# A change to a kernel

A Trainium2 kernel in raw Bass. Each change is traced through the code before it is run; then its result is given, and at the end why.

## The inputs

From the reference program:

~~~python
D_MODEL = 1024
BATCH = 1
SEQ = 1024
DEPTH = 1
CHUNK = 64
NORM_EPS = 1e-6
ROPE_THETA = 500000.0
HEAD_DIM = 64
ATT_HEADS = (D_MODEL // 2) // HEAD_DIM
ATT_KV_HEADS = ATT_HEADS // 4
Q_PER_KV = ATT_HEADS // ATT_KV_HEADS
ATT_ROT_DIM = HEAD_DIM // 4
IDX_HEADS = 8
IDX_DIM = 32
IDX_ROT_DIM = IDX_DIM // 4
TOPK_MAX = 256
Q_BLOCK = 128
ATT_WIDTH = ATT_HEADS * HEAD_DIM
MLSTM_HEAD_DIM = 128
MLSTM_HEADS = (D_MODEL // 2) // MLSTM_HEAD_DIM
MLSTM_WIDTH = MLSTM_HEADS * MLSTM_HEAD_DIM
CONV_WIDTH = 4
MIX_WIDTH = ATT_WIDTH + MLSTM_WIDTH
PROJ_SIZES = (
    ATT_WIDTH,
    ATT_KV_HEADS * HEAD_DIM,
    ATT_KV_HEADS * HEAD_DIM,
    IDX_HEADS * IDX_DIM,
    IDX_DIM,
    IDX_HEADS,
    MLSTM_WIDTH,
    MLSTM_WIDTH,
    MLSTM_WIDTH,
    MLSTM_HEADS,
    MLSTM_HEADS,
    MLSTM_WIDTH,
)
PROJ_WIDTH = sum(PROJ_SIZES)
N_EXPERTS = 32
TOP_K = 4
EXPERT_DIM = D_MODEL
SWIGLU_ALPHA = 1.702
SWIGLU_LIMIT = 7.0
EXPERT_BLOCK = 128
_drawn_inputs = setup_inputs
def setup_inputs(seed: int = 0) -> dict:
    key = jax.random.key(seed)
    ks = jax.random.split(key, 20)
    def nrm(k, shape, scale):
        return jax.random.normal(k, shape, jnp.float32) * scale
    return {
        'x': nrm(ks[0], (BATCH, SEQ, D_MODEL), 1.0),
        'mix_norm_w': 1.0 + nrm(ks[1], (DEPTH, D_MODEL), 0.02),
        'w_in': nrm(ks[2], (DEPTH, D_MODEL, PROJ_WIDTH), D_MODEL ** -0.5),
        'conv_w': nrm(ks[3], (DEPTH, CONV_WIDTH, 2 * MLSTM_WIDTH), CONV_WIDTH ** -0.5),
        'conv_b': nrm(ks[4], (DEPTH, 2 * MLSTM_WIDTH), 0.02),
        'igate_b': nrm(ks[5], (DEPTH, MLSTM_HEADS), 0.1),
        'fgate_b': 3.0 + nrm(ks[6], (DEPTH, MLSTM_HEADS), 0.5),
        'mlstm_norm_w': 1.0 + nrm(ks[7], (DEPTH, MLSTM_WIDTH), 0.02),
        'w_out': nrm(ks[8], (DEPTH, MIX_WIDTH, D_MODEL), MIX_WIDTH ** -0.5),
        'ffn_norm_w': 1.0 + nrm(ks[9], (DEPTH, D_MODEL), 0.02),
        'router_w': nrm(ks[10], (DEPTH, D_MODEL, N_EXPERTS), D_MODEL ** -0.5),
        'router_b': nrm(ks[11], (DEPTH, N_EXPERTS), 0.01),
        'w_gate_up': nrm(ks[12], (DEPTH, N_EXPERTS, D_MODEL, 2 * EXPERT_DIM), D_MODEL ** -0.5),
        'b_gate_up': nrm(ks[13], (DEPTH, N_EXPERTS, 2 * EXPERT_DIM), 0.02),
        'w_down': nrm(ks[14], (DEPTH, N_EXPERTS, EXPERT_DIM, D_MODEL), EXPERT_DIM ** -0.5),
        'b_down': nrm(ks[15], (DEPTH, N_EXPERTS, D_MODEL), 0.02),
        'final_norm_w': 1.0 + nrm(ks[16], (D_MODEL,), 0.02),
    }
def setup_inputs(seed=0):
    import zlib
    import numpy as np
    out = dict(_drawn_inputs(seed))
    spreads = {}
    factors = {'igate_b': 8.0, 'b_gate_up': 5.338, 'b_down': 6.181, 'final_norm_w': 2.856}
    for name, (base, spread) in spreads.items():
        noise = np.random.default_rng([zlib.crc32(name.encode()), seed]).standard_normal(out[name].shape)
        drawn = base * np.exp(spread * noise) if base else spread * noise
        out[name] = jnp.asarray(drawn.astype(out[name].dtype))
    for name, factor in factors.items():
        out[name] = (out[name] * factor).astype(out[name].dtype)
    return out
~~~

## The kernel

This version passes the check below. Parts that the changes do not touch are left out, as marked.

~~~python
from contextlib import ExitStack
import numpy as np
import concourse.bass as bass
from concourse import mybir
F32 = mybir.dt.float32
F32R = mybir.dt.float32r
I32 = mybir.dt.int32
U32 = mybir.dt.uint32
ALU = mybir.AluOpType
ACT = mybir.ActivationFunctionType
AX = mybir.AxisListType
P = 128
T = 1024
D = 1024
# ... lines 15 to 26 left out
E, TOP = 32, 4
# ... lines 28 to 33 left out
LARGE = 16
MAIN, OVER = P, P // 4
GROUPS = P // OVER
NLMAX = E
ROW_S, ROW_L, ROW_X = 0, LARGE, 2 * LARGE
ROW_O = ROW_X + NLMAX + 2
NROWS = ROW_O + LARGE + 2
# ... lines 41 to 113 left out
DEST_STEPS = 50
BE_STEPS = 10
# ... lines 116 to 118 left out
        self.eng, self.sem, self.n = eng, sem, 0
# ... lines 120 to 126 left out
class Semaphores:
    def __init__(self, sem):
# ... lines 129 to 131 left out
        self.ld_wn = sem("ld_wn")
# ... lines 133 to 175 left out
        self.st_mo0 = sem("st_mo0")
        self.st_mo1 = sem("st_mo1")
        self.a_lt = sem("a_lt")
        self.g_conv = sem("g_conv")
        self.a_silu = sem("a_silu")
        self.ld_mo0 = sem("ld_mo0")
        self.ld_mo1 = sem("ld_mo1")
        self.g_m1 = sem("g_m1")
        self.p_s1 = sem("p_s1")
        self.a_s1 = sem("a_s1")
        self.g_w = sem("g_w")
        self.p_nd = sem("p_nd")
        self.a_nd = sem("a_nd")
        self.a_dec = sem("a_dec")
        self.p_in = sem("p_in")
        self.a_in = sem("a_in")
        self.g_n = sem("g_n")
        self.p_up = sem("p_up")
        self.a_up = sem("a_up")
        self.g_st = sem("g_st")
        self.a_abs = sem("a_abs")
        self.g_h = sem("g_h")
        self.a_sq = sem("a_sq")
        self.g_rs = sem("g_rs")
        self.a_mt = sem("a_mt")
        self.a_hn = sem("a_hn")
        self.p_m3 = sem("p_m3")
        self.g_mix = sem("g_mix")
        self.p_s = sem("p_s")
        self.v_msk = sem("v_msk")
        self.v_nm = sem("v_nm")
        self.a_exp = sem("a_exp")
        self.p_pt = sem("p_pt")
        self.a_pt = sem("a_pt")
        self.p_pv = sem("p_pv")
        self.v_rs = sem("v_rs")
        self.v_arow = sem("v_arow")
        self.a_at = sem("a_at")
        self.a_qkhi = sem("a_qkhi")
        self.p_fold = sem("p_fold")
        self.v_qklo = sem("v_qklo")
        self.g_wolo = sem("g_wolo")
        self.ld_wo = sem("ld_wo")
        self.a_mxhi = sem("a_mxhi")
        self.v_mxlo = sem("v_mxlo")
        self.p_out = sem("p_out")
        self.v_x2 = sem("v_x2")
        self.st_x0 = sem("st_x0")
        self.st_x1 = sem("st_x1")
        self.v_h2 = sem("v_h2")
        self.st_h0 = sem("st_h0")
        self.st_h1 = sem("st_h1")
        self.p_h2t = sem("p_h2t")
        self.a_h2t = sem("a_h2t")
        self.p_lg = sem("p_lg")
        self.v_lg = sem("v_lg")
        self.ld_rw = sem("ld_rw")
        self.v_route = sem("v_route")
        self.a_gexp = sem("a_gexp")
        self.p_rank = sem("p_rank")
# ... lines 236 to 241 stand in the diff
        self.v_be = sem("v_be")
        self.a_hot = sem("a_hot")
        self.v_idx = sem("v_idx")
        self.ld_g = [sem("ld_g%d" % k) for k in range(RING)]
        self.e_hi = sem("e_hi")
        self.e_lo = sem("e_lo")
        self.p_pc = sem("p_pc")
        self.e_sel = sem("e_sel")
        self.e_act = sem("e_act")
        self.e_sg = sem("e_sg")
        self.p_eat = sem("p_eat")
        self.e_ah = sem("e_ah")
        self.e_al = sem("e_al")
        self.e_y = sem("e_y")
        self.st_y = sem("st_y")
        self.g_cur = sem("g_cur")
        self.g_turn = sem("g_turn")
        self.ld_xg = sem("ld_xg")
        self.p_xt = sem("p_xt")
        self.e_xh = sem("e_xh")
        self.e_xl = sem("e_xl")
        self.ld_xo = sem("ld_xo")
        self.p_xo = sem("p_xo")
        self.e_yo = sem("e_yo")
        self.e_over = sem("e_over")
        self.e_xoh = sem("e_xoh")
        self.e_sgo = sem("e_sgo")
        self.p_ao = sem("p_ao")
        self.e_aoh = sem("e_aoh")
        self.st_yo = sem("st_yo")
        self.ld_x3 = [sem("ld_x3%d" % t) for t in range(2)]
        self.s_turn = sem("s_turn")
        self.st_o = sem("st_o")
def build(nc, I, out):
    def scratch(name, shape, dt):
        return nc.dram_tensor(name, shape, dt, kind="Internal").ap()
    with ExitStack() as ctx:
        base = nc.sbuf_base
        base += -base % 64
        limit = nc.sbuf_usable_end
        used = {}
        def at(name, offset, shape, dt=F32):
            n = 4 * int(np.prod(shape[1:]))
            assert base + offset + n <= limit, (name, offset, n, limit - base)
            used[name] = (offset, offset + n)
            return nc.alloc_sbuf_tensor_at(name, shape, dt, offset=base + offset)
        def sem(name):
            return ctx.enter_context(nc.semaphore(name))
        KB = 1024
        cst = at("cst", 0, [P, CW])
        small0 = 4 * CW + (-4 * CW) % 64
        cols = at("cols", small0, [P, COLS])
        o = small0 + 4 * COLS
        R0 = o
        def const(name, p0=0, p1=None, c0=0, c1=None):
            a, rows, w = CONST[name]
            return cst[p0:rows if p1 is None else p1, a + c0:a + (w if c1 is None else c1)]
        ident = const("ident")
        seen = cst[:, CONST["seen"][0]:CONST["seen"][0] + 2 * P]
        taken = [0]
# ... lines 302 to 411 left out
        F_ = R0
# ... lines 413 to 420 left out
        idxo = at("idxo", F_ + 99 * KB, [P, NROWS - ROW_O], I32)
        wgo = at("wgo", F_ + 99 * KB + 128, [P, NROWS - ROW_O])
        repo = at("repo", F_ + 99 * KB + 256, [P, NROWS - ROW_O])
        ath = at("ath", F_ + 100 * KB, [P, KC, P], F32R)
        atl = at("atl", F_ + 104 * KB, [P, KC, P], F32R)
        xg = at("xg", F_ + 112 * KB, [P, D])
# ... lines 427 to 439 left out
        wn3 = at("wn3", F_ + 175 * KB, [P, D])
        K0 = F_ + 180 * KB
        idx = at("idx", K0, [P, NROWS], I32)
# ... lines 443 to 445 left out
        bei = at("bei", K0 + 1536, [P, NROWS], I32)
# ... lines 447 to 451 left out
        gcur, gcuro, scur, scuro = [at(n_, K0 + 3840 + 32 * k_, [P, 1], I32) for k_, n_ in enumerate(
            ("gcur", "gcuro", "scur", "scuro"))]
# ... lines 454 to 478 left out
        h2_d = scratch("h2_d", (T + MAIN + OVER, D), F32)
        be_d = scratch("be_d", (NROWS, 1), I32)
        gu_w = I["w_gate_up"].rearrange("o e (c p) n -> (o e) p c n", p=P)
        dn_w = I["w_down"].rearrange("o e (c p) n -> (o e) p c n", p=P)
# ... lines 483 to 489 left out
        w_in = I["w_in"].rearrange("o (c p) n -> p (o c) n", p=P)
# ... lines 491 to 495 left out
        class Unit:
            def __init__(self, loop, a, b, kind):
                self.loop, self.a, self.b, self.kind = loop, a, b, kind
            def nth(self, per, k):
                return self.loop * (self.a * per) + (self.b * per + k)
# ... lines 501 to 507 left out
        XBANK = {"L": 6, "S": 2, "X": 2}
        XNEXT = {"L": 1, "S": 0, "X": 0}
        @block.sync
        def _(sp):
            for t in range(NT):
                if t >= XBUF:
                    sp.wait_ge(s.v_xn, t - XBUF + 1)
                sp.dma_start(xt[:, t % XBUF, :], I["x"][0, t * P:(t + 1) * P, :]).then_inc(ld_xt[t % XBUF], 16)
                if t == 0:
                    sp.dma_start(wnb[:], I["mix_norm_w"][0:1, :].to_broadcast([P, D])).then_inc(s.ld_wn, 16)
                if t == 1:
                    sp.dma_start(cst[:], I["c_const"]).then_inc(s.ld_const, 16)
# ... lines 520 to 523 left out
            sp.dma_start(igb[0:MH, :], I["igate_b"].rearrange("o h -> h o")).then_inc(s.ld_gate, 16)
            sp.dma_start(fgb[0:MH, :], I["fgate_b"].rearrange("o h -> h o")).then_inc(s.ld_gate, 16)
            sp.dma_start(carry[0:MH, :], I["c_carry"]).then_inc(s.ld_gate, 16)
            sp.dma_start(rope_i[:], I["c_rope_i"]).then_inc(s.ld_rope, 16)
            with nc.allow_non_contiguous_dma(reason="small columns"):
                for f in range(8):
                    for k in range(CONV):
                        sp.dma_start(convw[:, f, k:k + 1], I["conv_w"][0, k, f * P:(f + 1) * P].unsqueeze(1)).then_inc(s.ld_small, 16)
                    sp.dma_start(convb[:, f:f + 1], I["conv_b"][0, f * P:(f + 1) * P].unsqueeze(1)).then_inc(s.ld_small, 16)
                for h in range(MH):
                    sp.dma_start(mnw[:, h:h + 1], I["mlstm_norm_w"][0, h * P:(h + 1) * P].unsqueeze(1)).then_inc(s.ld_small, 16)
            for f in range(2, NFT):
# ... lines 536 to 538 left out
                if f == 5:
                    sp.wait_ge(s.a_relu, 48)
                    sp.wait_ge(s.p_is, 48)
                    sp.dma_start(rope_q[:], I["c_rope_q"]).then_inc(s.ld_rope, 16)
# ... lines 543 to 545 left out
            sp.wait_ge(st_mo[0], 32)
            sp.wait_ge(st_mo[1], 32)
            sp.wait_ge(s.p_ft, NFT)
            for c in range(NT):
                if c >= 2:
                    sp.wait_ge(s.g_mix, c - 1)
                sp.dma_start(m_o[:, c % 2, :, :], mo_d[:, :, c * P:(c + 1) * P].rearrange("h p t -> p h t")).then_inc(
                    (s.ld_mo0, s.ld_mo1)[c % 2], 16)
            sp.wait_ge(s.g_mix, NT)
            sp.wait_ge(s.p_up, NT)
            for c in range(KC):
                if c < 4:
                    for k in range(KVH):
                        sp.dma_start(wo_raw[c][HD * k:HD * k + HD, :],
                                     I["w_out"][0, HD * (4 * k + c):HD * (4 * k + c) + HD, :]).then_inc(s.ld_wo, 16)
                else:
                    sp.dma_start(wo_raw[c][:], I["w_out"][0, c * P:(c + 1) * P, :]).then_inc(s.ld_wo, 16)
            sp.wait_ge(s.a_at, NT)
            sp.dma_start(wn2[:], I["ffn_norm_w"][0:1, :].to_broadcast([P, D])).then_inc(s.ld_wn, 16)
            sp.dma_start(rw[:], I["router_w"].rearrange("o (c p) n -> p (o c) n", p=P)).then_inc(s.ld_rw, 16)
            sp.dma_start(rb[:], I["router_b"][0:1, :].to_broadcast([P, E])).then_inc(s.ld_rw, 16)
            for t in range(NT + 1):
                if t < NT:
                    if t >= 2:
                        sp.wait_ge(s.v_x2, t - 1)
                    sp.dma_start(xr[:, t % 2, :], I["x"][0, t * P:(t + 1) * P, :]).then_inc(ld_x[t % 2], 16)
                if t >= 1:
                    rows = slice((t - 1) * P, t * P)
                    sp.wait_ge(s.v_x2, t)
                    sp.dma_start(x2_d[rows, :], x2[:, (t - 1) % 2, :]).then_inc(st_x[(t - 1) % 2], 16)
                    sp.wait_ge(s.v_h2, t)
                    sp.dma_start(h2_d[rows, :], h2[:, (t - 1) % 2, :]).then_inc(st_h[(t - 1) % 2], 16)
            sp.dma_start(slots[:], I["c_slots"]).then_inc(s.ld_bias, 16)
            for h in range(2):
                rows = slice(E * h, E * h + E)
                sp.dma_start(braw[rows, 0:2 * D], I["b_gate_up"][0, :, :]).then_inc(s.ld_bias, 16)
                sp.dma_start(braw[rows, 2 * D:3 * D], I["b_down"][0, :, :]).then_inc(s.ld_bias, 16)
            sp.wait_ge(s.v_dest, SORTED_STEPS)
            sp.dma_start(be_d[0:E, :].rearrange("r o -> o r"), bei[0:1, 0:E]).then_inc(s.st_be, 16)
            sp.wait_ge(s.st_be, 16)
            def load(u, m, e):
                before = u.kind if m >= RING else {"L": "S", "S": "L", "X": "X"}[u.kind]
                if before == "L":
                    sp.wait_ge(s.p_pc, u.nth(PIECES, m + 1))
                else:
                    sp.wait_ge(s.e_lo, u.nth(PIECES, m + 1))
                slot = m % RING
                if m < 8:
                    c0, k0 = D * (m // 2 % 2) + 512 * (m // 4), 4 * (m % 2)
                    src = gu_w[bass.ds(e, 1), :, k0:k0 + 4, c0:c0 + 512].rearrange("o p c n -> (o p) c n")
                    sp.dma_start(gu_piece(e_raw, slot), src).then_inc(s.ld_g[slot], 16)
                else:
                    k0 = 2 * (m - 8)
                    src = dn_w[bass.ds(e, 1), :, k0:k0 + 2, :].rearrange("o p c n -> (o p) c n")
                    sp.dma_start(dn_piece(e_raw, slot), src).then_inc(s.ld_g[slot], 16)
            def loads(u, here, after, following):
                for m in range(3, PIECES):
                    load(u, m, here)
                for m in range(3):
                    load(Unit(u.loop, u.a, u.b + 1, after), m, following)
# ... lines 606 to 625 stand in the diff
                loads(Unit(j, 1, 2 * LARGE, "X"), ex, "X", en)
            last = Unit(nl, 1, 2 * LARGE, "X")
            sp.wait_ge(s.st_yo, 16 * LARGE + 16)
            for done, value in ((s.e_lo, last.nth(PIECES, RING + 2)), (s.e_hi, last.nth(PIECES, 3)),
                                (s.p_pc, last.nth(PIECES, RING)), (s.st_y, last.nth(16, 16))):
                sp.wait_ge(done, value)
                sp.sem_inc(s.s_turn, 1)
            for h in range(2):
                for t in range(NT // 2 * h, NT // 2 * (h + 1)):
                    sp.dma_start(x3[:, t, :], x2_d[t * P:(t + 1) * P, :]).then_inc(s.ld_x3[h], 16)
            for t in range(NT):
                sp.wait_ge(s.v_rcp, 2 * NT + 2 * t + 2)
                sp.dma_start(out[0, t * P:(t + 1) * P, :], ot[:, t, :]).then_inc(s.st_o, 16)
            sp.wait_ge(s.st_o, 16 * NT)
        landed = [sum(16 * len(fts[g]) for g in range(f % 2, f + 1, 2)) for f in range(NFT)]
        @block.gpsimd
        def _(gp):
            conv = Steps(gp, s.g_conv)
            def convolve(n):
                f, step = n // CONV_STEPS, n % CONV_STEPS
                if step == 0:
                    gp.wait_ge(s.a_ev, FT_MQK + f + 1)
                    if f >= 1:
                        gp.wait_ge(s.a_silu, f)
                    conv(nc.gpsimd.tensor_scalar(ctmp[:], mqk[:, f, 4:4 + T], convw[:, f, 3:4], convb[:, f:f + 1], ALU.mult, ALU.add))
                elif step % 2 == 1:
                    k = step // 2
                    conv(nc.gpsimd.tensor_scalar(cmul[:], mqk[:, f, 1 + k:1 + k + T], convw[:, f, k:k + 1], 1.0, ALU.mult, ALU.mult))
                    conv.done()
                else:
                    conv(nc.gpsimd.tensor_tensor(ctmp[:], ctmp[:], cmul[:], ALU.add))
                    conv.done()
            nc.gpsimd.memset(mss, 1.0).then_inc(s.g_stack, 1)
            for f in range(NFT):
                gp.wait_ge(s.a_whi, f + 1)
                if f >= 2:
                    gp.wait_ge(s.p_ft, f - 1)
                nc.gpsimd.tensor_tensor(w_lo[:, f % 2, :, :], w_raw[:, f % 2, :, :],
                                        w_hi[:, f % 2, :, :].bitcast(F32), ALU.subtract).then_inc(s.g_wlo, 1)
                if f == 3:
                    nc.gpsimd.memset(stack[:], 0.0).then_inc(s.g_stack, 1)
                if f == FT_MQK:
                    gp.wait_ge(s.v_score, 6 * 9)
                    gp.wait_ge(s.v_gate, 12)
                    gp.wait_ge(s.p_iwt, 1)
                    gp.wait_ge(s.p_mcol, 1)
                    nc.gpsimd.memset(mqk[:, :, 0:4], 0.0).then_inc(s.g_zero, 1)
                    gp.wait_ge(s.v_ra, 3)
                    nc.gpsimd.memset(mvtok[:, :, :, MD:MD + 1], 1.0).then_inc(s.g_zero, 1)
                if FT_Q + 2 <= f <= FT_K + 2:
                    j = f - 2 - FT_Q
                    ft = qt[:, j, :] if j < 4 else kt[:]
                    gp.wait_ge(s.ld_rope, 32)
                    gp.wait_ge(s.a_rq, j + 1)
                    nc.gpsimd.tensor_tensor(qtmp[:], qtmp[:], rope_q[:, 1, :], ALU.mult).then_inc(s.g_rq, 1)
                    nc.gpsimd.tensor_tensor(ft, ft, rope_q[:, 0, :], ALU.mult).then_inc(s.g_rq, 1)
                    gp.wait_ge(s.g_rq, 3 * j + 2)
                    nc.gpsimd.tensor_tensor(ft, ft, qtmp[:], ALU.add).then_inc(s.g_rq, 1)
                if f == FT_MQK + 2:
                    gp.wait_ge(s.g_rq, 15)
# ... lines 686 to 702 left out
            def m_quotient(c):
# ... lines 704 to 711 left out
                nc.gpsimd.tensor_tensor(m_h[:], m_n[:, :, 0:MD], mrd.unsqueeze(2).to_broadcast([P, MH, MD]), ALU.mult).then_inc(s.g_h, 1)
# ... lines 713 to 740 left out
                    m_sum(c)
                    m_state(c)
            gp.wait_ge(s.ld_wo, 16 * (KC + 4))
            for c in range(KC):
                nc.gpsimd.tensor_copy(wo_hi[:, c, :], wo_raw[c][:]).then_inc(s.g_wolo, 1)
                gp.wait_ge(s.g_wolo, 2 * c + 1)
                nc.gpsimd.tensor_tensor(wo_lo[c][:], wo_raw[c][:], wo_hi[:, c, :].bitcast(F32), ALU.subtract).then_inc(s.g_wolo, 1)
            nc.gpsimd.dma_start(x2_d[T:T + MAIN + OVER, :], I["x"][0, 0:MAIN + OVER, :]).then_inc(s.st_y, 16)
            nc.gpsimd.dma_start(h2_d[T:T + MAIN + OVER, :], I["x"][0, 0:MAIN + OVER, :]).then_inc(s.st_yo, 16)
            gp.wait_ge(s.g_wolo, 2 * KC)
            gp.wait_ge(s.p_lg, NT)
            nc.gpsimd.memset(bias[2 * E:P, :].bitcast(F32), 0.0).then_inc(s.g_bias, 1)
            gp.wait_ge(s.v_x2, NT)
            gp.wait_ge(s.g_bias, 1)
            nc.gpsimd.memset(fresh[:], 1.0).then_inc(s.g_bias, 1)
            gp.wait_ge(s.g_bias, 2)
            nc.gpsimd.memset(fresh[:, :, 0:1], 0.0).then_inc(s.g_bias, 1)
            gp.wait_ge(s.g_bias, 3)
            nc.gpsimd.tensor_tensor(earlier[:], const("before"), const("ones"), ALU.subtract).then_inc(s.g_bias, 1)
            gp.wait_ge(s.g_bias, 4)
            nc.gpsimd.tensor_copy(every[:], const("ones")).then_inc(s.g_bias, 1)
            for k in range(2):
                gp.wait_ge(st_x[k], 16 * NT // 2)
                gp.wait_ge(st_h[k], 16 * NT // 2)
            def gather(u, col, cur):
                gp.wait_ge(s.p_xt, u.nth(1, 0))
                gp.sem_inc(s.g_turn, 1)
                nc.gpsimd.tensor_copy(gcur[:], idx[:, bass.ds(col, 1)]).then_inc(s.g_cur, 1)
                gp.wait_ge(s.g_cur, cur)
                gp.sem_inc(s.g_turn, 1)
                nc.gpsimd.indirect_dma_start(xg[:], None, h2_d[:, :],
                                             bass.IndirectOffsetOnAxis(ap=gcur[:], axis=0)).then_inc(s.ld_xg, 16)
            def gather_over(v, col, cur):
                gp.wait_ge(s.p_xo, v.nth(1, 0))
                gp.sem_inc(s.g_turn, 1)
                nc.gpsimd.tensor_copy(gcuro[0:OVER, :], idx[0:OVER, bass.ds(col, 1)]).then_inc(s.g_cur, 1)
                gp.wait_ge(s.g_cur, cur)
                gp.sem_inc(s.g_turn, 1)
                nc.gpsimd.indirect_dma_start(xgo[0:OVER, :], None, h2_d[:, :],
                                             bass.IndirectOffsetOnAxis(ap=gcuro[0:OVER, :], axis=0)).then_inc(s.ld_xo, 16)
            def scatter(u, col, cur):
                gp.wait_ge(s.st_y, u.nth(16, 16))
                gp.sem_inc(s.g_turn, 1)
                nc.gpsimd.tensor_copy(scur[:], idx[:, bass.ds(col, 1)]).then_inc(s.g_cur, 1)
                gp.wait_ge(s.g_cur, cur)
                gp.wait_ge(s.e_y, u.nth(1, 2))
                gp.sem_inc(s.g_turn, 1)
                nc.gpsimd.indirect_dma_start(x2_d[:, :], bass.IndirectOffsetOnAxis(ap=scur[:], axis=0),
                                             ym[:], None, compute_op=ALU.add).then_inc(s.st_y, 16)
            x2_quarters = x2_d.rearrange("r (b n) -> (r b) n", b=GROUPS)
            def scatter_over(u, v, col, cur):
                gp.wait_ge(s.st_yo, v.nth(16, 16))
                gp.sem_inc(s.g_turn, 1)
                nc.gpsimd.tensor_copy(scuro[:], idxo[:, bass.ds(col, 1)]).then_inc(s.g_cur, 1)
                gp.wait_ge(s.g_cur, cur)
                gp.wait_ge(s.e_yo, v.nth(1, 2))
                gp.wait_ge(s.st_y, u.nth(16, 32))
                gp.sem_inc(s.g_turn, 1)
                nc.gpsimd.indirect_dma_start(x2_quarters, bass.IndirectOffsetOnAxis(ap=scuro[:], axis=0),
                                             yo[:], None, compute_op=ALU.add).then_inc(s.st_yo, 16)
            gp.wait_ge(s.v_dest, DEST_STEPS)
# ... lines 802 to 815 stand in the diff
                gather(Unit(i, 2, 2, "S"), i + ROW_L + 1, i * 6 + 4)
                gather_over(Unit(i, 1, 1, "S"), i + ROW_O + 1, i * 6 + 5)
                scatter(large, i + ROW_L, i * 6 + 6)
                scatter_over(large, Unit(i, 1, 0, "L"), i, i * 6 + 7)
                gather(Unit(i, 2, 3, "L"), i + ROW_S + 1, i * 6 + 8)
                gp.wait_ge(s.st_yo, Unit(i, 1, 0, "L").nth(16, 32))
                scatter(small, i + ROW_S, i * 6 + 9)
            gp.wait_ge(s.ld_xg, 16 * (2 * LARGE + 2))
            with gp.Fori(0, nl) as j:
                gather(Unit(j, 1, 2 * LARGE + 1, "X"), j + ROW_X + 1, j * 2 + 6 * LARGE + 4)
                scatter(Unit(j, 1, 2 * LARGE, "X"), j + ROW_X, j * 2 + 6 * LARGE + 5)
            last = Unit(nl, 1, 2 * LARGE, "X")
            gp.wait_ge(s.ld_xo, 16 * LARGE + 16)
            gp.wait_ge(s.ld_xg, last.nth(16, 32))
        @block.scalar
        def _(act):
            act.wait_ge(s.g_stack, 1)
            nc.scalar.activation(rstd[:, 0:MH], mss, ACT.Sqrt, bias=EPS, scale=1.0 / D)
            def ht_hi_of(t):
                act.wait_ge(s.p_ht, t + 1)
                nc.scalar.activation(ht_hi[:, :, t * P:(t + 1) * P],
                                     pair(2 * (t % 2)).rearrange("p (c n) -> p c n", c=KC), ACT.Copy).then_inc(s.a_hthi, 1)
            def hi(f):
                act.wait_ge(ld_w[f % 2], landed[f])
                if f >= 2:
                    act.wait_ge(s.p_ft, f - 1)
                nc.scalar.activation(w_hi[:, f % 2, :, :], w_raw[:, f % 2, :, :], ACT.Copy).then_inc(s.a_whi, 1)
            for t in range(NT):
                act.wait_ge(ld_xt[t % XBUF], 16 * (t // XBUF + 1))
                if t >= XBUF:
                    act.wait_ge(s.p_ht, t - XBUF + 1)
                nc.scalar.activation(xn[:, t % XBUF, :], xt[:, t % XBUF, :], ACT.Square, accum_out=ss[:, t:t + 1]).then_inc(s.a_square, 1)
                act.wait_ge(s.a_square, t + 1)
                nc.scalar.activation(rstd[:, t:t + 1], ss[:, t:t + 1], ACT.Sqrt, bias=EPS, scale=1.0 / D).then_inc(s.a_root, 1)
                if t >= 1:
                    ht_hi_of(t - 1)
                if t in (4, 6):
                    hi(t // 2 - 2)
            ht_hi_of(NT - 1)
            def evacuate(f):
                act.wait_ge(s.p_ft, f + 1)
                src = pair(4 + 2 * (f % 2))
                if f < FT_IK:
                    nc.scalar.activation(iqt[:, f, :], src, ACT.Copy).then_inc(s.a_ev, 1)
                elif f == FT_IK:
                    nc.scalar.activation(ikt[:], src, ACT.Copy).then_inc(s.a_ev, 1)
                elif f == FT_SMALL:
                    nc.scalar.activation(iwt[0:IH, :], src[64:64 + IH, :], ACT.Copy, scale=1.0 / 16.0).then_inc(s.a_ev, 1)
                elif f < FT_K:
                    nc.scalar.activation(qt[:, f - FT_Q, :], src, ACT.Copy).then_inc(s.a_ev, 1)
                elif f == FT_K:
                    nc.scalar.activation(kt[:], src, ACT.Copy).then_inc(s.a_ev, 1)
                elif f == FT_V or FT_MV <= f < FT_MO:
                    if f == FT_V:
                        act.wait_ge(s.g_rq, 15)
                    else:
                        act.wait_ge(s.p_vt, 1 if f < FT_MV + 2 else f - FT_MV)
                    nc.scalar.activation(vtmp[:, f % 2, :], src, ACT.Copy).then_inc(s.a_ev, 1)
                elif f < FT_MV:
                    if f == FT_MQK:
# ... lines 876 to 1111 left out
            def hi(u, m):
                if m >= PIECES:
                    u, m = Unit(u.loop, u.a, u.b + 1, u.kind), m - PIECES
# ... lines 1115 to 1137 left out
            def y_out(u, col):
                act.wait_ge(s.p_pc, u.nth(PIECES, PIECES + RING))
                act.wait_ge(s.st_y, u.nth(16, 16))
                nc.scalar.activation(ym[:], pair(4), ACT.Copy, scale=wgate[:, bass.ds(col, 1)]).then_inc(s.e_y, 1)
            def yo_out(u, v, col):
                act.wait_ge(s.p_pc, u.nth(PIECES, PIECES + RING))
                act.wait_ge(s.st_yo, v.nth(16, 16))
                nc.scalar.activation(yo[:], ps[:, 2, 0:D // GROUPS], ACT.Copy, scale=wgo[:, bass.ds(col, 1)]).then_inc(s.e_yo, 1)
            nl = act.value_load(nbi[0:1, 0:1], min_val=1, max_val=NLMAX)
# ... lines 1147 to 1150 left out
            first = Unit(0, 2, 0, "L")
# ... lines 1152 to 1155 left out
            xo_hi(Unit(0, 1, 0, "L"))
            def act_large(i):
                u, v = Unit(i, 2, 0, "L"), Unit(i, 1, 0, "L")
# ... lines 1159 to 1179 left out
                y_out(u, i + ROW_L)
                yo_out(u, v, i)
            def act_small(u, col, v):
# ... lines 1183 to 1188 left out
                if u.kind == "S":
# ... lines 1190 to 1204 left out
            with act.Fori(0, LARGE) as i:
                act_large(i)
                act_small(Unit(i, 2, 1, "S"), i + ROW_S, Unit(i, 1, 1, "S"))
            with act.Fori(0, nl) as j:
                act_small(Unit(j, 1, 2 * LARGE, "X"), j + ROW_X, None)
# ... lines 1210 to 1219 left out
        def _(pe):
# ... lines 1221 to 1484 left out
            pe.wait_ge(s.v_dest, CHOSEN_STEPS)
            nc.tensor.matmul(ps[:, 7, 0:NT * E], earlier[:], chosen[:].rearrange("p e t -> p t e"), start=True, stop=False,
                             skip_group_check=True)
            pe.wait_ge(s.v_dest, CHOSEN_STEPS + 1)
# ... lines 1489 to 1498 left out
            pe.wait_ge(s.v_dest, DEST_STEPS)
            nl = pe.value_load(nbi[0:1, 0:1], min_val=1, max_val=NLMAX)
# ... lines 1501 to 1507 left out
            def x_transposes(bank):
                for k in range(KC):
                    m = nc.tensor.transpose(pair(bank)[:, k * P:(k + 1) * P], xg[:, k * P:(k + 1) * P], ident)
# ... lines 1511 to 1530 left out
            def gu_step(u, v, p):
                j, g, half, buf = p // 4, p // 2 % 2, p % 2, 1 if u.kind == "S" else 0
# ... lines 1533 to 1539 left out
                if u.kind == "L" and half == 0:
# ... lines 1541 to 1556 left out
            def a_transposes(u, v, j):
# ... lines 1558 to 1561 left out
                if u.kind == "L":
                    pe.wait_ge(s.e_over, v.nth(8, 8 + 4 * j + 4))
                    nc.tensor.transpose(ps[:, 7, P * j:P * j + P], ao[:], ident).then_inc(s.p_ao, 1)
            def dn_step(u, v, p):
# ... lines 1566 to 1571 left out
                if u.kind == "L" and q % 2 == 0:
# ... lines 1573 to 1593 left out
            def unit(u, v):
                for p in range(8):
                    gu_step(u, v, p)
                    if u.kind == "L" and p == 2:
                        pe.wait_ge(s.ld_xg, u.nth(16, 32))
                        x_transposes(6)
                    if u.kind == "S" and p == 4:
                        pe.wait_ge(s.e_yo, Unit(v.loop, 1, 0, "L").nth(1, 2))
                        pe.wait_ge(s.ld_xg, u.nth(16, 32))
# ... lines 1603 to 1605 left out
                    if p == 5:
                        if u.kind == "L":
                            pe.wait_ge(s.e_xl, u.nth(1, 2))
                        a_transposes(u, v, 0)
                for p in range(8, PIECES):
                    dn_step(u, v, p)
                    if u.kind == "X" and p == 8:
                        pe.wait_ge(s.ld_xg, u.nth(16, 48))
                        x_transposes(2)
            pe.wait_ge(s.v_idx, 2)
            pe.wait_ge(s.v_be, BE_STEPS)
            pe.wait_ge(s.a_bias, 2)
            pe.wait_ge(s.g_bias, 5)
            pe.wait_ge(s.ld_xg, 16)
# ... lines 1620 to 1622 left out
            with pe.Fori(0, LARGE) as i:
                unit(Unit(i, 2, 0, "L"), Unit(i, 1, 0, "L"))
                unit(Unit(i, 2, 1, "S"), Unit(i, 1, 1, "S"))
            with pe.Fori(0, nl) as j:
                unit(Unit(j, 1, 2 * LARGE, "X"), None)
        @block.vector
        def _(dve):
            dve.wait_ge(s.ld_wn, 16)
# ... lines 1631 to 1703 left out
            gate(nc.vector.tensor_tensor(chunks(stack[32:32 + MH, :]), chunks(row_t[heads, :]),
                                         row_b[heads, 0:NT].unsqueeze(2).to_broadcast([MH, NT, P]), ALU.add))
            gate(nc.vector.tensor_tensor(chunks(stack[64:64 + MH, :]), chunks(stack[0:MH, :]),
                                         chunks(row_t[heads, :])[:, :, P - 1:P].to_broadcast([MH, NT, P]), ALU.add))
# ... lines 1708 to 1794 left out
            dve.wait_ge(s.ld_wn, 32)
# ... lines 1796 to 1807 left out
            r(nc.vector.tensor_tensor(gates, best[:, :, 0:TOP], best[:, :, 0:1].to_broadcast([P, NT, TOP]), ALU.subtract))
            r(nc.vector.tensor_copy(bestf, besti))
            r.done()
            r(nc.vector.tensor_tensor(oneh[:], const("experts").unsqueeze(1).unsqueeze(1).to_broadcast([P, TOP, NT, E]),
                                      bestf[:, :, 0:TOP].rearrange("p t k -> p k t").unsqueeze(3).to_broadcast([P, TOP, NT, E]),
# ... lines 1813 to 1815 left out
            d = Steps(dve, s.v_dest)
# ... lines 1817 to 1830 left out
            d(nc.vector.tensor_tensor(gates, gates, gsum.unsqueeze(2).to_broadcast([P, NT, TOP]), ALU.mult))
# ... lines 1832 to 1835 left out
            d(nc.vector.tensor_tensor(cmp[:, 0:E, :], skey[:].unsqueeze(1).to_broadcast([P, E, E]),
                                      skey[:].unsqueeze(2).to_broadcast([P, E, E]), ALU.is_gt))
# ... lines 1838 to 1847 left out
            d(nc.vector.tensor_scalar(bei[:, 0:E], order[:], -1.0, None, ALU.mult))
            d.done()
            d(nc.vector.tensor_scalar(bei[:, 0:E], bei[:, 0:E], E - 1, None, ALU.bitwise_and))
            assert d.n == SORTED_STEPS, d.n
            d(nc.vector.tensor_scalar(islarge[:], srank[:], float(LARGE), None, ALU.is_ge))
# ... lines 1853 to 1855 left out
            d(nc.vector.tensor_scalar(offb[:], srank[:], float(MAIN), float(MAIN * (ROW_O - LARGE - 1)), ALU.mult, ALU.add))
# ... lines 1857 to 1859 left out
            d(nc.vector.tensor_tensor(stepc[:], over[:].unsqueeze(2).to_broadcast([P, E, CAPT]),
                                      const("steps").unsqueeze(1).to_broadcast([P, E, CAPT]), ALU.is_gt))
# ... lines 1862 to 1869 left out
            d(nc.vector.tensor_scalar(offc[:], offc[:], float(MAIN), float(MAIN * ROW_X), ALU.mult, ALU.add))
# ... lines 1871 to 1880 left out
            def each(a):
                return a[:].unsqueeze(1).to_broadcast([P, NT, E])
# ... lines 1883 to 1894 left out
            d(nc.vector.tensor_tensor(oneh[:], oneh[:], place[:].unsqueeze(1).to_broadcast([P, TOP, NT, E]), ALU.mult))
# ... lines 1896 to 1908 left out
            d(nc.vector.tensor_tensor(val[:], slots[:, 1 + MAIN:1 + MAIN + NT].unsqueeze(2).to_broadcast([P, NT, TOP]), posf[:], ALU.subtract))
            d.done()
            assert d.n == DEST_STEPS, d.n
# ... lines 1912 to 1914 left out
            for q in range(QUARTERS):
# ... lines 1916 to 1921 left out
                hot(nc.vector.tensor_tensor(one_s, slots[:, 1:1 + MAIN].unsqueeze(1).to_broadcast([P, n, MAIN]),
                                            pos_.unsqueeze(2).to_broadcast([P, n, MAIN]), ALU.is_equal))
                hot(nc.vector.tensor_tensor(one_r, slots[:, 1:1 + NROWS].unsqueeze(1).to_broadcast([P, n, NROWS]),
                                            row_.unsqueeze(2).to_broadcast([P, n, NROWS]), ALU.is_equal))
                hot.done()
                hot(nc.vector.tensor_tensor(half[:, at_:at_ + n, 0, :], one_r, val_.unsqueeze(2).to_broadcast([P, n, NROWS]), ALU.mult))
            b = Steps(dve, s.v_be)
            b(nc.vector.tensor_copy(bef[:, 0:E], bei[:, 0:E]))
# ... lines 1930 to 1932 left out
            b(nc.vector.tensor_scalar(sel[:], const("ones"), selcol[:, ROW_L:ROW_L + 1], None, ALU.mult))
            b(nc.vector.tensor_scalar(selo[:], const("ones", c1=OVER), selcol[:, ROW_L:ROW_L + 1], None, ALU.mult))
# ... lines 1935 to 1937 left out
            nc.vector.tensor_scalar(idx[:], ps[:, 6, 0:NROWS], slots[:, 0:1], None, ALU.add).then_inc(s.v_idx, 1)
            nc.vector.tensor_copy(wgate[:], ps[:, 6, NROWS:2 * NROWS]).then_inc(s.v_idx, 1)
            for b_ in range(GROUPS):
                rows = slice(OVER * b_, OVER * b_ + OVER)
                nc.vector.tensor_copy(repo[rows, :], ps[0:OVER, 6, ROW_O:NROWS])
                m = nc.vector.tensor_copy(wgo[rows, :], ps[0:OVER, 6, NROWS + ROW_O:2 * NROWS])
            m.then_inc(s.v_idx, 1)
            dve.wait_ge(s.v_idx, 3)
            nc.vector.tensor_scalar(idxo[:], repo[:], float(GROUPS), slots[:, 1 + MAIN + NT:2 + MAIN + NT], ALU.mult, ALU.add).then_inc(s.v_idx, 1)
            b(nc.vector.tensor_tensor(cmp[:], bend.unsqueeze(1).to_broadcast([P, NLMAX + 2, E]),
                                      const("units").unsqueeze(2).to_broadcast([P, NLMAX + 2, E]), ALU.is_le))
            b.done()
            b(nc.vector.tensor_reduce(bef[:, ROW_X:ROW_O], cmp[:], AX.X, ALU.add))
            b.done()
            b(nc.vector.tensor_scalar(bef[:, ROW_X:ROW_O], bef[:, ROW_X:ROW_O], float(E - 1), None, ALU.min))
            b.done()
            b(nc.vector.tensor_copy(bei[:, ROW_X:ROW_O], bef[:, ROW_X:ROW_O]))
            b(nc.vector.tensor_scalar(selcol[:, ROW_X:ROW_O], bef[:, ROW_X:ROW_O], const("rowe"), None, ALU.is_equal))
            assert b.n == BE_STEPS, b.n
            b.done()
            dve.sem_inc(s.e_sel, 1)
            def lo(u, m):
                if m >= PIECES:
                    u, m = Unit(u.loop, u.a, u.b + 1, u.kind), m - PIECES
# ... lines 1962 to 1997 left out
            def choose(u, col, both):
                dve.wait_ge(s.p_pc, u.nth(PIECES, 9 + RING))
                c = nc.vector.tensor_scalar(sel[:], const("ones"), selcol[:, bass.ds(col, 1)], None, ALU.mult)
                if both:
                    c = nc.vector.tensor_scalar(selo[:], const("ones", c1=OVER), selcol[:, bass.ds(col, 1)], None, ALU.mult)
                c.then_inc(s.e_sel, 1)
            nl = dve.value_load(nbi[0:1, 0:1], min_val=1, max_val=NLMAX)
            dve.sem_inc(s.e_act, 8)
            dve.sem_inc(s.e_over, 8)
            dve.wait_ge(s.e_act, 8)
            dve.wait_ge(s.e_over, 8)
            first = Unit(0, 2, 0, "L")
            lo(first, 0)
            lo(first, 1)
            dve.wait_ge(s.e_xh, 1)
            nc.vector.tensor_tensor(xl[:, 0, :, :], pair(2).rearrange("p (k n) -> p k n", k=KC), xh[:, 0, :, :].bitcast(F32),
                                    ALU.subtract).then_inc(s.e_xl, 1)
            def dve_large(i):
                u, v = Unit(i, 2, 0, "L"), Unit(i, 1, 0, "L")
                lo(u, 2)
                lo(u, 3)
                g_out(u, 0)
                go_out(u, v, 0)
                lo(u, 4)
                x_lo(u)
                lo(u, 5)
                a_out(u, 0)
                ao_out(u, v, 0)
                lo(u, 6)
                lo(u, 7)
                at_lo(u, 0)
                g_out(u, 1)
                go_out(u, v, 1)
                lo(u, 8)
                lo(u, 9)
                a_out(u, 1)
                ao_out(u, v, 1)
                lo(u, 10)
                at_lo(u, 1)
                lo(u, 11)
                choose(u, i + ROW_S, False)
                lo(u, 12)
                lo(u, 13)
            def dve_small(u, following):
                lo(u, 2)
                lo(u, 3)
                g_out(u, 0)
                lo(u, 4)
                lo(u, 5)
                a_out(u, 0)
                lo(u, 6)
                if u.kind == "S":
                    x_lo(u)
                lo(u, 7)
                at_lo(u, 0)
                g_out(u, 1)
                lo(u, 8)
                lo(u, 9)
                a_out(u, 1)
                lo(u, 10)
                if u.kind == "X":
                    x_lo(u)
                at_lo(u, 1)
                lo(u, 11)
                choose(u, following, u.kind == "S")
                lo(u, 12)
                lo(u, 13)
            with dve.Fori(0, LARGE) as i:
                dve_large(i)
# ... lines 2067 to 2073 stand in the diff
                dve.wait_ge(s.v_rcp, 2 * NT + 2 * t + 1)
                nc.vector.scalar_tensor_tensor(out=ot[:, t, :], in0=x3[:, t, :], scalar=rinv[:, t:t + 1],
                                               in1=wn3[:], op0=ALU.mult, op1=ALU.mult).then_inc(s.v_rcp, 1)
        bctx.close()
_INS = ['x', 'mix_norm_w', 'w_in', 'conv_w', 'conv_b', 'igate_b', 'fgate_b', 'mlstm_norm_w', 'w_out', 'ffn_norm_w',
        'router_w', 'router_b', 'w_gate_up', 'b_gate_up', 'w_down', 'b_down', 'final_norm_w']
def kernel(**inputs):
    import numpy as _np
    import concourse.bacc as _bacc
    from concourse import mybir as _mybir
    from concourse.bass_utils import run_bass_kernel_spmd as _run
    nc = _bacc.Bacc("TRN2", target_bir_lowering=False, num_devices=1)
    held = {name: _np.ascontiguousarray(inputs[name]) for name in _INS}
    held["c_const"], held["c_carry"], held["c_slots"] = CONST_ARRAY, CARRY, unused_slots()
    held["c_rope_q"], held["c_rope_i"] = rope_tables(HD, HD // 4), rope_tables(ID, ID // 4)
    arrays = {f"in_{name}_dram": a for name, a in held.items()}
    I = {name: nc.dram_tensor(f"in_{name}_dram", a.shape, _mybir.dt.from_np(a.dtype), kind="ExternalInput").ap()
         for name, a in held.items()}
    out = nc.dram_tensor("out_0_dram", (1, T, D), F32, kind="ExternalOutput").ap()
    build(nc, I, out)
    r = _run(nc, [arrays], core_ids=[0])
    return r.results[0]["out_0_dram"]
~~~

## The check

Each version is built for the chip and then run in the instruction-level simulator with its race detector on. The run must end, and the outputs must be finite and agree with the reference within bounds. A version can fail by a data race, a semaphore race, a deadlock, NaN or inf, wrong values, a read of memory that it has not written, or a refusal by the build. The simulator fills memory that was never written with NaN and refuses most reads of bytes that still belong to an earlier tile.

## Change 1, to the kernel above

~~~diff
--- before.py
+++ after.py
@@ -236,6 +236,8 @@
         self.v_dest = sem("v_dest")
         self.v_hot = sem("v_hot")
         self.st_be = sem("st_be")
+        self.st_bx = sem("st_bx")
+        self.ld_wn3 = sem("ld_wn3")
         self.ld_bias = sem("ld_bias")
         self.a_bias = sem("a_bias")
         self.g_bias = sem("g_bias")
@@ -606,20 +608,18 @@
             e0 = sp.value_load(be_d[ROW_L:ROW_L + 1, 0:1], min_val=0, max_val=E - 1)
             for m in range(3):
                 load(Unit(0, 2, 0, "L"), m, e0)
-            sp.wait_ge(s.v_be, BE_STEPS)
-            sp.dma_start(be_d[ROW_X:ROW_O, :].rearrange("r o -> o r"), bei[0:1, ROW_X:ROW_O]).then_inc(s.st_be, 16)
-            sp.dma_start(wn3[:], I["final_norm_w"].rearrange("(o n) -> o n", o=1).to_broadcast([P, D])).then_inc(s.ld_wn, 16)
+            with sp.Fori(0, LARGE) as i:
+                el = sp.value_load(be_d[bass.ds(i + ROW_L, 1), 0:1], min_val=0, max_val=E - 1)
+                es = sp.value_load(be_d[bass.ds(i + ROW_S, 1), 0:1], min_val=0, max_val=E - 1)
+                loads(Unit(i, 2, 0, "L"), el, "S", es)
+                sp.wait_ge(s.st_bx, 16)
+                en = sp.value_load(be_d[bass.ds(i + ROW_L + 1, 1), 0:1], min_val=0, max_val=E - 1)
+                loads(Unit(i, 2, 1, "S"), es, "L", en)
             for k in range(2):
                 sp.wait_ge(st_x[k], 16 * NT // 2)
                 sp.wait_ge(st_h[k], 16 * NT // 2)
-            sp.wait_ge(s.st_be, 32)
+            sp.wait_ge(s.v_dest, DEST_STEPS)
             nl = sp.value_load(nbi[0:1, 0:1], min_val=1, max_val=NLMAX)
-            with sp.Fori(0, LARGE) as i:
-                el = sp.value_load(be_d[bass.ds(i + ROW_L, 1), 0:1], min_val=0, max_val=E - 1)
-                es = sp.value_load(be_d[bass.ds(i + ROW_S, 1), 0:1], min_val=0, max_val=E - 1)
-                en = sp.value_load(be_d[bass.ds(i + ROW_L + 1, 1), 0:1], min_val=0, max_val=E - 1)
-                loads(Unit(i, 2, 0, "L"), el, "S", es)
-                loads(Unit(i, 2, 1, "S"), es, "L", en)
             with sp.Fori(0, nl) as j:
                 ex = sp.value_load(be_d[bass.ds(j + ROW_X, 1), 0:1], min_val=0, max_val=E - 1)
                 en = sp.value_load(be_d[bass.ds(j + ROW_X + 1, 1), 0:1], min_val=0, max_val=E - 1)
@@ -802,14 +802,19 @@
             nl = gp.value_load(nbi[0:1, 0:1], min_val=1, max_val=NLMAX)
             gp.wait_ge(s.st_y, 16)
             gp.wait_ge(s.st_yo, 16)
+            gp.wait_ge(s.v_idx, 1)
+            nc.gpsimd.tensor_copy(gcur[:], idx[:, ROW_L:ROW_L + 1]).then_inc(s.g_cur, 1)
+            gp.wait_ge(s.g_cur, 1)
+            nc.gpsimd.indirect_dma_start(xg[:], None, h2_d[:, :],
+                                         bass.IndirectOffsetOnAxis(ap=gcur[:], axis=0)).then_inc(s.ld_xg, 16)
             gp.wait_ge(s.v_idx, 4)
-            nc.gpsimd.tensor_copy(gcur[:], idx[:, ROW_L:ROW_L + 1]).then_inc(s.g_cur, 1)
             nc.gpsimd.tensor_copy(gcuro[0:OVER, :], idx[0:OVER, ROW_O:ROW_O + 1]).then_inc(s.g_cur, 1)
             gp.wait_ge(s.g_cur, 2)
-            nc.gpsimd.indirect_dma_start(xg[:], None, h2_d[:, :],
-                                         bass.IndirectOffsetOnAxis(ap=gcur[:], axis=0)).then_inc(s.ld_xg, 16)
             nc.gpsimd.indirect_dma_start(xgo[0:OVER, :], None, h2_d[:, :],
                                          bass.IndirectOffsetOnAxis(ap=gcuro[0:OVER, :], axis=0)).then_inc(s.ld_xo, 16)
+            gp.wait_ge(s.v_be, BE_STEPS)
+            gp.dma_start(be_d[ROW_X:ROW_O, :].rearrange("r o -> o r"), bei[0:1, ROW_X:ROW_O]).then_inc(s.st_bx, 16)
+            gp.dma_start(wn3[:], I["final_norm_w"].rearrange("(o n) -> o n", o=1).to_broadcast([P, D])).then_inc(s.ld_wn3, 16)
             gather(Unit(0, 2, 1, "L"), ROW_S, 3)
             with gp.Fori(0, LARGE) as i:
                 large, small = Unit(i, 2, 0, "L"), Unit(i, 2, 1, "S")
@@ -2067,7 +2072,7 @@
                 dve_small(Unit(i, 2, 1, "S"), i + ROW_L + 1)
             with dve.Fori(0, nl) as j:
                 dve_small(Unit(j, 1, 2 * LARGE, "X"), j + ROW_X + 1)
-            dve.wait_ge(s.ld_wn, 48)
+            dve.wait_ge(s.ld_wn3, 16)
             for t in range(NT):
                 dve.wait_ge(s.a_root, 2 * NT + t + 1)
                 nc.vector.reciprocal(rinv[:, t:t + 1], rstd[:, t:t + 1]).then_inc(s.v_rcp, 1)
~~~

### Trace

1. The hunks in order:
   - `Semaphores` gains `st_bx` and `ld_wn3`.
   - SP: the large/small loop moves ahead of the `st_x`/`st_h` waits and of the `nl` load. The `v_be` wait, the `be_d[ROW_X:ROW_O]` store, the `wn3` load and `wait_ge(s.st_be, 32)` leave SP. A wait on `st_bx` enters the loop before `en`, and `nl` is now behind `v_dest`.
   - GpSimd: the first `xg` gather moves from behind `v_idx` 4 to behind `v_idx` 1. `gcuro` and `xgo` stay behind 4. The `be_d` tail store and the `wn3` load are added behind `v_be`.
   - Vector: the final wait becomes `ld_wn3` 16.

2. Semaphore budget. Two names are added. The printed list, with its omitted part, comes to roughly 155 plus `RING`. The Trainium skill gives 256 per NeuronCore, of which some are reserved; two more likely fit.

3. Which `be_d` rows does SP read before the tail lands? `ROW_S`=0, `ROW_L`=16, `ROW_X`=32, `ROW_O`=66. `be_d[0:E]` covers rows 0 to 31 and lands before `sp.wait_ge(s.st_be, 16)`.
   - i=0: `el` row 16, `es` row 0, `en` row 17.
   - i=7: rows 23, 7, 24.
   - i=15: rows 31, 15, and `en` row 32, which is the first row of the tail.
   - `sp.wait_ge(s.st_bx, 16)` stands before every `en`, so row 32 is ordered. The extra loop reads rows 32 and up after that same wait. GpSimd writes only rows 32 to 65, disjoint from what SP reads earlier.

4. Is the source of the tail complete? `bei[:, ROW_X:ROW_O]` is written by the copy just before the `selcol` step; `assert b.n == BE_STEPS` follows. `gp.wait_ge(s.v_be, BE_STEPS)` covers it. The shape is [1,34] on both sides with the same dtype, legal from the Pool queue. A single DMA raises `st_bx`, to 16.

5. Can the new wait form a cycle? SP in the first L unit issues pieces 3 to 13, then three S pieces, and needs PE progress through `p_pc`. PE needs `v_idx` 2, `v_be`, `a_bias`, `g_bias`, `ld_xg` 16 and the pieces. GpSimd supplies `ld_xg` before the tail store, and its waits include `v_idx` 1, `v_idx` 4 and `v_be`. Vector reaches `BE_STEPS` after idx with only waits on its own counts printed, `v_idx` 3 and the `b.done()` calls. None of these depends on SP passing `st_bx`, so there is no cycle.

6. Moved gather. `idx` is written by the instruction that makes the first printed `v_idx` increment. The next is `wgate`, on the same engine; the Trainium skill says the Vector queue is strict FIFO. So value 1 means idx is complete. The index copy into `gcur` makes `g_cur` 1 and is waited for. The `gcuro` copy makes 2 and is waited for. `gather(Unit(0, 2, 1, "L"), ROW_S, 3)` expects 3. The numbering agrees.

7. Does the earlier gather hit live bytes of `xg` (F_+112 to 116 KB)? Between `v_idx` 1 and 4 Vector writes `wgate`, `repo`, `wgo` and `idxo`. The last three lie at 99 KB plus small offsets, below `ath` at 100 KB. `wgate` and `slots` have omitted offsets. The `cmp` writes after `v_idx` 4 were never ordered before this gather, so they decide nothing new. The rows of `h2_d` are ready: GpSimd waited for both `st_h` and for `st_yo` 16. The second gather overwrites `gcur` and `xg` only after `p_xt` reaches `u.nth(1, 0)` = 1.

8. `wn3`, F_+175 to 179 KB, 4 KB, ends below K0 at 180. It was written after `v_be`, and it still is. GpSimd has also waited for `v_x2`, `st_x` and `st_h`, so no order is visibly lost. The broadcast repeats a source, which is allowed. Vector waits for `ld_wn3` 16, raised once. `ld_wn` now ends at 32, and its earlier waits are 16 and 32.

9. Waits that left SP. `nl` previously followed `v_be`; now `v_dest` at `DEST_STEPS`, the same guard PE and GpSimd use for `nbi`. The read now happens after 32 units. Would `nbi` be overwritten in the loop? Its offset is left out. The final `x2_d` reads keep `st_x`, and the `st_y` and `st_yo` waits before them stay.

10. The main question: pieces 3 and onward of the first L unit can now be issued before `v_be`, `st_x` and `st_h`. For the slots to match across units, `RING` must divide `PIECES`. With m up to 13 and waits such as `u.nth(PIECES, PIECES + RING)`, `PIECES` looks like 14, so `RING` is plausibly 7. Then m=3 to 6 take the branch `before` = "S" and wait only for `e_lo` 4 to 7, which come from a starting credit in omitted lines.

11. What could lie in those slots (four 8 KB pieces)? Candidates are the routing temporaries, `braw`, and the `x2` and `h2` buffers whose stores used to be waited for. SP already issues pieces 0 to 2 with neither those store waits nor `v_be`, so slots 0 to 2 are known free; slots 3 to 6 are not shown. The offset of `e_raw` and the place of the credit are left out. A data race is possible here but no printed line shows one. For m=7 the wait is `p_pc` 8, which needs one piece finished by PE, and PE starts only after `v_be`; from there on the old order holds.

12. Registers: SP no longer carries `nl` through the loop, so pressure falls. The final `sp.wait_ge` values use `nl` loaded before `last`, which is defined in time.

13. Weighing. Counts, rows and the new semaphores close. The riskiest new access is the early write of `e_raw` slots 3 and up, held only by the `e_lo` wait in `load`; for the tail read at row 32 the closing line is `sp.wait_ge(s.st_bx, 16)`. The forecast is a pass, with a data race over the early weight loads as the main alternative.

Verdict before the run: it passes the check (chance of passing: 73 in 100).

### Result

The version passed the check. It also gave the right result on a Trainium2 chip.

## Why change 1 passed

A near version failed with a semaphore race:

~~~text
SemaphoreRace: Pool (I-1433) increments semaphore 209:st_be from 16 to 32 and is not ordered after SP (I-435)'s wait for it >= 16, which can be met by SP (I-432) (incremented it to 16) and also by this update: on hardware the wait may pass after either.
~~~

From that version to this one:

~~~diff
--- before.py
+++ after.py
@@ -237,4 +237,6 @@
         self.v_hot = sem("v_hot")
         self.st_be = sem("st_be")
+        self.st_bx = sem("st_bx")
+        self.ld_wn3 = sem("ld_wn3")
         self.ld_bias = sem("ld_bias")
         self.a_bias = sem("a_bias")
@@ -611,5 +613,5 @@
                 es = sp.value_load(be_d[bass.ds(i + ROW_S, 1), 0:1], min_val=0, max_val=E - 1)
                 loads(Unit(i, 2, 0, "L"), el, "S", es)
-                sp.wait_ge(s.st_be, 32)
+                sp.wait_ge(s.st_bx, 16)
                 en = sp.value_load(be_d[bass.ds(i + ROW_L + 1, 1), 0:1], min_val=0, max_val=E - 1)
                 loads(Unit(i, 2, 1, "S"), es, "L", en)
@@ -812,6 +814,6 @@
                                          bass.IndirectOffsetOnAxis(ap=gcuro[0:OVER, :], axis=0)).then_inc(s.ld_xo, 16)
             gp.wait_ge(s.v_be, BE_STEPS)
-            gp.dma_start(be_d[ROW_X:ROW_O, :].rearrange("r o -> o r"), bei[0:1, ROW_X:ROW_O]).then_inc(s.st_be, 16)
-            gp.dma_start(wn3[:], I["final_norm_w"].rearrange("(o n) -> o n", o=1).to_broadcast([P, D])).then_inc(s.ld_wn, 16)
+            gp.dma_start(be_d[ROW_X:ROW_O, :].rearrange("r o -> o r"), bei[0:1, ROW_X:ROW_O]).then_inc(s.st_bx, 16)
+            gp.dma_start(wn3[:], I["final_norm_w"].rearrange("(o n) -> o n", o=1).to_broadcast([P, D])).then_inc(s.ld_wn3, 16)
             gather(Unit(0, 2, 1, "L"), ROW_S, 3)
             with gp.Fori(0, LARGE) as i:
@@ -2071,5 +2073,5 @@
             with dve.Fori(0, nl) as j:
                 dve_small(Unit(j, 1, 2 * LARGE, "X"), j + ROW_X + 1)
-            dve.wait_ge(s.ld_wn, 48)
+            dve.wait_ge(s.ld_wn3, 16)
             for t in range(NT):
                 dve.wait_ge(s.a_root, 2 * NT + t + 1)
~~~

The easiest place to break is the store of `be_d[ROW_X:ROW_O]`, which now leaves from the Pool queue while SP still has its own store of `be_d[0:E]` to wait for.

The last wait before Pool's store is `gp.wait_ge(s.v_be, BE_STEPS)`, and none of Pool's earlier printed waits needs SP to be past its wait on `st_be`. Vector reaches that count without needing SP to have passed `sp.wait_ge(s.st_be, 16)`. In the near version both stores raised `st_be`, so the wait for 16 could be met by either. SP might then read rows 0 to 31 before they land. The message says exactly this: Pool I-1433 raises `st_be` from 16 to 32, unordered after SP I-435's wait, which SP I-432 or Pool's update can meet. I-432 is likely the `be_d[0:E]` store.

Here `.then_inc(s.st_bx, 16)` leaves `st_be` with one printed source. `sp.wait_ge(s.st_bx, 16)` stands before every `en`, so row 32, read at i=15, has landed. The rule comes from the message. The DMA skill page agrees that two DMAs in flight on one semaphore can fill each other's count.

In the passing kernel before the change, SP issued the second store after its own wait for the first. `ld_wn3` was not named in the message. Pool's load follows `v_be`, which Vector finishes after its `ld_wn` wait for 32.

The trace in hindsight. The forecast was right. Steps 3 and 4 decide it: row 32 is behind `st_bx`, and "A single DMA raises `st_bx`". No step explains why sharing `st_be` would fail.

Step 5, "pieces 3 to 13", is false. With KC = 8, down pieces start at k0 = 0, 2, 4, 6, so m ends at 11. Step 10, "`PIECES` looks like 14", is false: it is 12, since `lo(u, 12)` and `lo(u, 13)` belong to the next unit. "plausibly 7" fails too, because 7 does not divide 12.

Step 2's "roughly 155" is too high: the list's lines allow about 146 plus `RING`. The message numbers `st_be` 209, so the margin is likely small.

More statements need `RING` = 7 and are false with it: step 10's "m=3 to 6" and "`e_lo` 4 to 7", step 11's "four 8 KB pieces" and "slots 3 to 6", and its claim that `p_pc` 8 "needs one piece finished by PE". The rest of step 11's slot doubt rested on left-out offsets; the pass settles it.

To carry over. When a DMA moves to another engine's queue, check every wait on the semaphore it raises: if the moved DMA's increment is ordered neither after a lower wait nor after the increments which that wait counted, that wait can be met by the wrong DMA. Then give the moved DMA its own semaphore.
